# A change to a kernel

A Trainium2 kernel in raw Bass. Each change is traced through the code before it is run; then its result is given, and at the end why.

## The inputs

From the reference program:

~~~python
D_MODEL = 2048
BATCH = 1
SEQ = 256
DEPTH = 1
MIX_WIDTH = D_MODEL
CONV_WIDTH = MIX_WIDTH // 2
CONV_GROUPS = 8
CONV_K = 3
ATTN_WIDTH = MIX_WIDTH - CONV_WIDTH
N_DIFF_HEADS = 8
DIFF_DK = ATTN_WIDTH // N_DIFF_HEADS // 2
DIFF_DV = 2 * DIFF_DK
FFN_DIM = 5632
Q_BLOCK = 128
EPS = 1e-6
IN_COLS = 3 * CONV_WIDTH + 3 * ATTN_WIDTH
kernel_name = "hybrid_conv_diffattn_macaron_block"
_drawn_inputs = setup_inputs
def setup_inputs(seed: int = 0) -> dict:
    key = jax.random.key(seed)
    ks = jax.random.split(key, 20)
    f32 = jnp.float32
    def w(k, shape, fan_in):
        return jax.random.normal(k, shape, f32) * fan_in ** -0.5
    def gain(k, shape):
        return 1.0 + 0.05 * jax.random.normal(k, shape, f32)
    return {
        "x": jax.random.normal(ks[0], (BATCH, SEQ, D_MODEL), f32),
        "ffn1_norm": gain(ks[1], (DEPTH, D_MODEL)),
        "ffn1_w_gate": w(ks[2], (DEPTH, D_MODEL, FFN_DIM), D_MODEL),
        "ffn1_w_up": w(ks[3], (DEPTH, D_MODEL, FFN_DIM), D_MODEL),
        "ffn1_w_down": w(ks[4], (DEPTH, FFN_DIM, D_MODEL), FFN_DIM),
        "mix_norm": gain(ks[5], (DEPTH, D_MODEL)),
        "w_in": w(ks[6], (DEPTH, D_MODEL, IN_COLS), D_MODEL),
        "conv_w": w(ks[7], (DEPTH, CONV_K, CONV_WIDTH), CONV_K),
        "lambda_q1": 0.1 * jax.random.normal(ks[8], (DEPTH, DIFF_DK), f32),
        "lambda_k1": 0.1 * jax.random.normal(ks[9], (DEPTH, DIFF_DK), f32),
        "lambda_q2": 0.1 * jax.random.normal(ks[10], (DEPTH, DIFF_DK), f32),
        "lambda_k2": 0.1 * jax.random.normal(ks[11], (DEPTH, DIFF_DK), f32),
        "subln_w": gain(ks[12], (DEPTH, DIFF_DV)),
        "w_out": w(ks[13], (DEPTH, MIX_WIDTH, D_MODEL), MIX_WIDTH),
        "ffn2_norm": gain(ks[14], (DEPTH, D_MODEL)),
        "ffn2_w_gate": w(ks[15], (DEPTH, D_MODEL, FFN_DIM), D_MODEL),
        "ffn2_w_up": w(ks[16], (DEPTH, D_MODEL, FFN_DIM), D_MODEL),
        "ffn2_w_down": w(ks[17], (DEPTH, FFN_DIM, D_MODEL), FFN_DIM),
        "final_norm": gain(ks[18], (D_MODEL,)),
    }
def setup_inputs(seed=0):
    import zlib
    import numpy as np
    out = dict(_drawn_inputs(seed))
    spreads = {}
    factors = {'lambda_k1': 8.0, 'lambda_q2': 8.0, 'subln_w': 2.925, 'ffn2_norm': 3.661}
    for name, (base, spread) in spreads.items():
        noise = np.random.default_rng([zlib.crc32(name.encode()), seed]).standard_normal(out[name].shape)
        drawn = base * np.exp(spread * noise) if base else spread * noise
        out[name] = __import__('jax').numpy.asarray(drawn.astype(out[name].dtype))
    for name, factor in factors.items():
        out[name] = (out[name] * factor).astype(out[name].dtype)
    return out
~~~

## The kernel

This version passes the check below. Parts that the changes do not touch are left out, as marked.

~~~python
import concourse.bass as bass
from concourse import mybir
from contextlib import ExitStack
F32 = mybir.dt.float32
F32R = mybir.dt.float32r
I32 = mybir.dt.int32
ALU = mybir.AluOpType
ACT = mybir.ActivationFunctionType
P = 128
QUADS = 4
MOVED = 16 * QUADS * QUADS
D = 2048
SEQ = 256
# ... lines 14 to 18 left out
KD = D // P
# ... lines 20 to 27 left out
BT = W // P
# ... lines 29 to 31 left out
FILL = 2 * KF * SEQ - 2 * KD * SEQ - 5 * TT * W - BT * (SEQ + 2) - 5 * BT * SEQ - 12 * P - 2 * DV
# ... lines 33 to 40 left out
Q, K, V, B, C, X = range(6)
PAIRED = {Q: K, V: B}
PART = {Q: 3 * HALF, K: 4 * HALF, V: 5 * HALF, B: 0, C: HALF, X: 2 * HALF}
# ... lines 44 to 47 left out
G, U, P1, P2, P3, P4, P5, P6, P7 = "G", "U", "P1", "P2", "P3", "P4", "P5", "P6", "P7"
CHAIN = (P1, P5, P3, P6, P7)
# ... lines 50 to 70 left out
    after = LAST_AFTER if c == FIRST else CHAIN_AFTER.get((n, m), ())
    late = [(c, p, 0) for p in LATE] if c in LATE_AFTER else []
    for kind, extra, after in ((G, rest + late, REST_AFTER.get(n, ()) + LATE_AFTER.get(c, ())), (U, chain, after)):
# ... lines 74 to 79 left out
FORMS = [len(order) for order in FFN_ORDER]
# ... lines 81 to 84 left out
def mix_unit(u):
    if u in PAIRED:
        return (0, P1, 1, P5, 2, P3, 3, P6, 4, P7, P2, P4, 5)
    return tuple(range(CD - 2 if u in PAIRED.values() else CD))
MIX_ORDER = [(j, u, k) for j in range(J) for u in (Q, K, V, B, C, X) for k in mix_unit(u)]
MIX_AT = {form: f for f, form in enumerate(MIX_ORDER)}
# ... lines 91 to 94 left out
def mix_problem(j, u):
    return len(PAIRED) * j + (0 if u in (Q, K) else 1)
# ... lines 97 to 103 left out
CH_MIX = CH_FFN1 + FORMS[0]
CH_OUT = CH_MIX + MIX_FORMS
# ... lines 106 to 108 left out
BLOCK_FORMS |= {CH_MIX + f for f, (_, _, k) in enumerate(MIX_ORDER) if k in CHAIN + (P2, P4)}
# ... lines 110 to 137 left out
TB_X1 = 0
TB_XM = TB_X1 + 2 * XG
# ... lines 140 to 142 left out
COLS = COL_CONV + 3 * (HALF // P)
class Steps:
    def __init__(self, eng, sem):
        self.eng, self.sem, self.base, self.n = eng, sem, 0, 0
# ... lines 147 to 150 left out
def hybrid_block(nc, x_in, wg1, wu1, wd1, w_in, w_out, wg2, wu2, wd2, gf, columns, lambdas, out):
    ctx = ExitStack()
    with ctx:
        def sb(name, shape, dt=F32):
            return ctx.enter_context(nc.sbuf_tensor(name, shape, dt))
        def sem(name):
            return ctx.enter_context(nc.semaphore(name))
# ... lines 158 to 162 left out
        with ExitStack() as region:
            first_tiles = BT * (GROUPS - 3)
# ... lines 165 to 176 left out
        with ExitStack() as region:
            part("yT_hi_front", [P, BT, SEQ])
            mix_b12 = part("mix_b12", [P, KC, W])
            part("yT_hi_back", [P, KD - 2 * BT, SEQ])
            part("yT_lo_front", [P, BT, SEQ])
# ... lines 182 to 184 left out
        part_s = {u: sb(f"part{u}", [P, TT, W]) for u in (Q, K, V, B, C)}
        q_quads = sb("q_quads", [P, QUADS, BT, TT, 32])
        qT = sb("qT", [P, BT, SEQ])
        kT = sb("kT", [P, QUADS, BT, TT, 32])
        bT = sb("bT", [P, QUADS, BT, TT, 32])
        conv = sb("conv", [P, BT, SEQ])
# ... lines 191 to 194 left out
        upad = sb("upad", [P, BT, SEQ + 2])
# ... lines 196 to 205 left out
        xT_hi = sb("xT_hi", [P, KD, SEQ], F32R)
        xT_lo = sb("xT_lo", [P, KD, SEQ], F32R)
# ... lines 208 to 237 left out
        cols = sb("cols", [P, COLS])
        gcol = sb("gcol", [P, BT])
        cw = sb("cw", [P, 3, BT])
# ... lines 241 to 256 left out
        def in_quads(tile):
            return tile[:].rearrange("p t n -> p (t n)").rearrange("p (q k t i) -> p q k t i", q=4, k=BT, t=TT)
# ... lines 259 to 275 left out
        def form_in(c, p, q):
            b11, b12, b22 = blocks(c)
            return {P1: b11, P5: b12, P3: b22, P6: b22, P7: b11, P2: b12, P4: b12}[p][q]
        def late_form_in(p):
            return {L1: first_late_b11, L5: first_late_b12, L3: first_late_b22, L6: first_late_b22, L7: first_late_b11,
                    L2: first_late_b12, L4: first_late_b12}[p]
        def mix_form_in(p):
            return {P1: mix_b11, P5: mix_b12[:], P3: mix_b22[:], P6: mix_b22[:], P7: mix_b11, P2: mix_b12[:], P4: mix_b12[:]}[p]
        def halves(tiles):
            return [[tiles[:, KC * k:KC * k + KC, t * P:(t + 1) * P] for k in range(2)] for t in range(TT)]
        lam_rows = turn_in[:, 1, 0:4 * DK].rearrange("p (a d) -> p a d", a=4)
        bank = [ctx.enter_context(nc.psum_tensor(f"bank{i}", [P, W], F32)) for i in range(8)]
        T_LOW, T_HIGH = (4, 5), (6, 7)
        raw_loaded = [sem(f"raw_loaded{i}") for i in range(RING)]
        x_loaded = [sem(f"x_loaded{i}") for i in range(XG)]
        cols_loaded = sem("cols_loaded")
        lam_loaded = sem("lam_loaded")
        gfin_loaded = sem("gfin_loaded")
        x_half = sem("x_half")
        half_loaded = sem("half_loaded")
        half_hi = sem("half_hi")
        half_lo = sem("half_lo")
        b11_loaded = [sem(f"b11_loaded{q}") for q in range(2)]
        b12_loaded = [sem(f"b12_loaded{q}") for q in range(2)]
        b22_loaded = [sem(f"b22_loaded{q}") for q in range(2)]
        summed = [sem(f"summed{q}") for q in range(2)]
        token_sums = [sem(f"token_sums{q}") for q in range(2)]
        token_hi = [sem(f"token_hi{q}") for q in range(2)]
        token_lo = [sem(f"token_lo{q}") for q in range(2)]
        late_b11_loaded = sem("late_b11_loaded")
        late_b12_loaded = sem("late_b12_loaded")
        late_b22_loaded = sem("late_b22_loaded")
        late_summed = sem("late_summed")
        late_added = sem("late_added")
        snapped = sem("snapped")
        kept_added = sem("kept_added")
        x_stored = sem("x_stored")
        spare_ready = sem("spare_ready")
        hi_ready = sem("hi_ready")
        lo_ready = sem("lo_ready")
# ... lines 316 to 319 left out
        turned_hi = sem("turned_hi")
# ... lines 321 to 364 left out
        def _(sp):
            def load(f, w, pair, col):
                m = RAW_OF[f]
                if m >= RING:
                    sp.wait_ge(lo_ready, FORM_OF_RAW[m - RING] + 1)
                src = w[0].rearrange("(k p) n -> p k n", p=P)[:, KC * pair:KC * pair + KC, bass.ds(col, W)]
                sp.dma_start(raw[m % RING][:], src).then_inc(raw_loaded[m % RING], 16)
            def load_x(g, rows=x_in[0]):
                src = rows.rearrange("(t p) n -> p t n", p=P)[:, :, g * W:(g + 1) * W]
                sp.dma_start(x[:, :, g * W:(g + 1) * W], src).then_inc(x_loaded[g], 16)
            def load_block(to, loaded, src_of, pair):
                w, col = src_of
                src = w[0].rearrange("(k p) n -> p k n", p=P)[:, KC * pair:KC * pair + KC, col:col + W]
                sp.dma_start(to[:], src).then_inc(loaded, 16)
            def load_mix_b11(j, u):
                load_block(mix_b11, b11_loaded[0], (w_in, j * W + PART[u]), 0)
            def load_mix_b12(j, u):
                load_block(mix_b12, b12_loaded[0], (w_in, j * W + PART[PAIRED[u]]), 0)
            def load_mix_b22(j, u):
                load_block(mix_b22, b22_loaded[0], (w_in, j * W + PART[PAIRED[u]]), 1)
            def load_mix_b21(j, u):
                sp.wait_ge(summed[0], SUMS * mix_groups_before(j, u) + 2)
                load_block(mix_b12, b12_loaded[0], (w_in, j * W + PART[u]), 1)
            def feed_mix(j, u):
                for k in mix_unit(u):
                    if k in CHAIN + (P2, P4):
                        continue
                    load(CH_MIX + MIX_AT[j, u, k], w_in, skipped_chunks(u) + k, j * W + PART[u])
# ... lines 393 to 402 stand in the diff
                            sp.wait_ge(lo_ready, CH_MIX + MIX_AT[j, V, P4] + 1)
                            load_mix_b11(j + 1, Q)
                        if k == 3:
                            load_mix_b12(j + 1, Q)
                        if k == 5:
                            load_mix_b22(j + 1, Q)
            def feed(ch, ffn, wg, wu, wd):
                def gates(c):
                    return (wg, c * W) if c < GROUPS else (wd, 2 * (c - GROUPS) * W)
                def ups(c):
                    return (wu, c * W) if c < GROUPS else (wd, (2 * (c - GROUPS) + 1) * W)
                def block_free(c, p, q):
                    if c == FIRST:
                        sp.wait_ge(lo_ready, ch + AT[ffn, c - 2, P4, 1] + 1)
                        sp.wait_ge(chunk_used, ch + AT[ffn, c - 2, P7, 1] + 1)
                    elif c == LAST:
                        sp.wait_ge(chunk_used, ch + AT[ffn, FIRST, G, 0])
                        if q == 0:
                            sp.wait_ge(lo_ready, ch + AT[ffn, FIRST, {P7: L7, P4: L4}[p], 0] + 1)
                    elif problems(ffn, c - 1) > q:
                        sp.wait_ge(lo_ready, ch + AT[ffn, c - 1, p, q] + 1)
                def load_b11(c):
                    for q in range(problems(ffn, c)):
                        block_free(c, P7, q)
# ... lines 427 to 433 left out
                def load_b21(c, q):
                    sp.wait_ge(summed[q], SUMS * groups_before(ffn, c, q) + 2)
                    load_block(blocks(c)[1][q], b12_loaded[q], gates(c), problem_chunks(c, q)[1])
                def load_late_b11(c):
                    if c == FIRST:
                        sp.wait_ge(chunk_used, ch + AT[ffn, GROUPS - 1, U, 3] + 1)
                    else:
                        sp.wait_ge(lo_ready, ch + AT[ffn, LAST, P7, 0] + 1)
                    load_block(first_late_b11, late_b11_loaded, gates(c), problem_chunks(c, problems(ffn, c))[0])
                def load_late_b12(c):
                    if c == FIRST:
                        sp.wait_ge(chunk_used, ch + AT[ffn, FIRST, G, 0])
                    else:
                        sp.wait_ge(lo_ready, ch + AT[ffn, LAST, P4, 0] + 1)
                    load_block(first_late_b12, late_b12_loaded, ups(c), problem_chunks(c, problems(ffn, c))[0])
                def load_late_b22(c):
                    if c == FIRST:
                        sp.wait_ge(chunk_used, ch + AT[ffn, GROUPS - 1, P4, 0] + 1)
                    else:
                        sp.wait_ge(lo_ready, ch + AT[ffn, LAST, P6, 0] + 1)
                    load_block(first_late_b22, late_b22_loaded, ups(c), problem_chunks(c, problems(ffn, c))[1])
                def load_late_b21(c):
                    sp.wait_ge(late_summed, SUMS * late_before(ffn, c) + 2)
# ... lines 457 to 462 left out
                for k in range(RING if ch == CH_FFN1 else 0, CD):
                    gate(0, k)
                    if ch == CH_FFN2 and k == 5:
                        sp.wait_ge(chunk_used, CH_MIX)
# ... lines 467 to 470 left out
                for c in range(ROUNDS):
# ... lines 472 to 500 left out
                    elif n == 1 and m == 2:
                        load_b12(c + 1, 0)
                        sp.wait_ge(squares_ready, XG)
                        sp.wait_ge(turned, 2 * XG)
# ... lines 505 to 530 left out
                    elif m:
                        up(c, 1)
                        load_b12(c + 1, 0)
                        if ffn:
                            sp.wait_ge(x_stored, 16 * XG)
                        else:
                            sp.wait_ge(squares_ready, XG)
                            sp.wait_ge(turned, 2 * XG)
# ... lines 539 to 549 left out
                    else:
                        for k in range(1, plain_chunks(ffn, c)):
                            up(c, k)
                            if ch == CH_FFN1 and c == LAST and k == 11:
                                sp.wait_ge(kept_added, 2)
                                sp.wait_ge(chunk_used, ch + AT[ffn, LAST, P4, 1] + 1)
                                load_mix_b11(0, Q)
                                load_mix_b12(0, Q)
                            if ch == CH_FFN1 and c == LAST and k == 14:
                                sp.wait_ge(chunk_used, ch + AT[ffn, LAST, U, 5] + 1)
                                load_mix_b22(0, Q)
                    if c + 1 < ROUNDS:
                        last = plain_chunks(ffn, c + 1) - 1
                        for k in range(last):
# ... lines 564 to 579 left out
                            if c + 1 == FIRST and k == 7:
                                sp.wait_ge(lo_ready, ch + AT[ffn, FIRST, P4, 0] + 1)
                                load_x(0, rows)
                                load_x(1, rows)
                            if c + 1 == LAST and k == 7:
                                sp.wait_ge(chunk_used, ch + AT[ffn, LAST, P7, 1] + 1)
# ... lines 586 to 592 left out
            def first_chunk(w):
# ... lines 594 to 596 left out
                sp.dma_start(x[:, :, 0:h], rows[:, :, 0:h]).then_inc(x_half, 16)
                sp.dma_start(raw[0][:, 0], src[:, 0, 0:W]).then_inc(half_loaded, 16)
                sp.dma_start(x[:, :, h:W], rows[:, :, h:W]).then_inc(x_loaded[0], 16)
                sp.dma_start(raw[0][:, 1], src[:, 1, 0:W]).then_inc(raw_loaded[0], 16)
# ... lines 601 to 612 left out
            for j in range(J):
                for u in (Q, K, V, B, C, X):
# ... lines 615 to 617 left out
            for t in range(TT):
                for g in (1, 0, 3):
                    sp.wait_ge(scaled[g % 2], (t * XG + g) // 2 + 1)
                    cs = slice(g * W, (g + 1) * W)
                    sp.dma_start(out[0, t * P:(t + 1) * P, cs], x[:, t, cs]).then_inc(stored, 16)
            sp.wait_ge(stored, 16 * XG * TT)
        @block.tensor
        def _(pe):
            def unit(base, second, hi, lo, chunks, k, order=None, tiles=range(TT)):
                pe.wait_ge(lo_ready, base + k + 1)
# ... lines 628 to 642 left out
            def chunk(f, ffn, c, second, k, opens, ends, tiles=range(TT)):
                slot = f % RING
                hi, lo = (xT_hi, xT_lo) if c < GROUPS else (hT_hi, hT_lo)
# ... lines 646 to 659 left out
            def product(f, to, hi, lo, opens=False, seen=False, on_sums=True):
                pe.wait_ge(lo_ready, f + 1)
# ... lines 662 to 672 left out
            def mark_written(f, ffn, first):
                if ffn:
                    pe.wait_ge(squares_ready, 3 * XG)
                pe.wait_ge(lo_ready, f + 1)
                for t in range(TT):
                    pe.matmul(bank[first + t][:], xT_hi[:, 0, 0:P], w_hi[f % RING][:, 0], start=True, stop=True)
            def block_product(ch, pr, ffn, c, p, q):
# ... lines 680 to 682 left out
                hi, lo = (xT_hi, xT_lo) if c < GROUPS else (hT_hi, hT_lo)
                a_hi, a_lo = halves(hi[:, KC * k:KC * k + 2 * KC]), halves(lo[:, KC * k:KC * k + 2 * KC])
                s_hi, s_lo = (halves(s) for s in sums_of_tokens(c, q)[1:])
# ... lines 686 to 706 left out
                if p == P7:
# ... lines 708 to 714 left out
            def late_product(ch, pr, ffn, c, p):
                f, mine, other, added = ch + AT[ffn, c, p, 0], 4 * (c % 2), 4 * ((c + 1) % 2), LATE_SUMS * late_before(ffn, c)
                k = problem_chunks(c, problems(ffn, c))[0]
                a_hi, a_lo = halves(hT_hi[:, KC * k:KC * k + 2 * KC]), halves(hT_lo[:, KC * k:KC * k + 2 * KC])
                s_hi, s_lo = (halves(s) for s in ((late_s_hi, late_s_lo) if c == FIRST else (first_s_hi, first_s_lo)))
# ... lines 720 to 740 left out
            def mix_chunk(f, u, k):
                slot, on_sums, last = f % RING, u in PAIRED.values(), len(mix_unit(u)) - 1 if u not in PAIRED else CD - 3
                pe.wait_ge(lo_ready, f + 1)
                for t in range(TT):
                    acc = bank[2 * (u % 2) + t][:]
                    ts = slice(t * P, (t + 1) * P)
                    for kk in range(KC):
                        kt = KC * (skipped_chunks(u) + k) + kk
                        pe.matmul(acc, xT_hi[:, kt, ts], w_hi[slot][:, kk], start=(k == 0 and kk == 0 and not on_sums), stop=False,
                                  skip_group_check=on_sums)
                        pe.matmul(acc, xT_hi[:, kt, ts], w_lo[slot][:, kk], start=False, stop=False, skip_group_check=on_sums)
                        mm = pe.matmul(acc, xT_lo[:, kt, ts], w_hi[slot][:, kk], start=False, stop=(k == last and kk == KC - 1),
# ... lines 753 to 756 left out
            def mix_product(j, u, p):
                f, snaps = CH_MIX + MIX_AT[j, u, p], mix_snaps_before(j, u)
                a_hi, a_lo = halves(xT_hi[:, 0:2 * KC]), halves(xT_lo[:, 0:2 * KC])
                s_hi, s_lo = halves(first_s_hi), halves(first_s_lo)
# ... lines 761 to 771 left out
                if p == P7:
# ... lines 773 to 775 left out
                    product(f, 0, a_hi[0][1], a_lo[0][1])
                if p == P4:
                    product(f, 1, a_hi[1][1], a_lo[1][1])
            def first_unit():
                for kk in range(KC):
                    pe.wait_ge(half_hi if kk == 0 else hi_ready, 1)
                    if kk == 0:
                        pe.wait_ge(turned_hi, TB_X1 + 1)
                    for t in range(TT):
                        pe.matmul(bank[t][:], xT_hi[:, kk, t * P:(t + 1) * P], w_hi[0][:, kk], start=(kk == 0), stop=False)
                    if kk == 0:
                        pe.wait_ge(turned_lo, TB_X1 + 1)
                    for t in range(TT):
                        pe.matmul(bank[t][:], xT_lo[:, kk, t * P:(t + 1) * P], w_hi[0][:, kk], start=False, stop=False)
# ... lines 790 to 797 stand in the diff
                    pe.wait_ge(drained[second], pair * TT)
            def turn(src, banks, t, done):
                for b in range(2):
                    for kk in range(2):
                        blk = 2 * b + kk
                        mm = pe.transpose(bank[banks[b]][:, kk * SEQ + t * P:kk * SEQ + (t + 1) * P],
                                          src[:, t, blk * P:(blk + 1) * P], ident[:])
                    if t == TT - 1:
                        mm.then_inc(done, 1)
            def turn_drained(tb, pair, second):
                pe.wait_ge(turned_lo, tb)
                for t in range(TT):
                    pe.wait_ge(drained[second], pair * TT + t + 1)
                    turn(turn_in, T_HIGH, t, turned)
            def turn_half(b, g=0):
                banks = T_LOW if g % 2 == 0 else T_HIGH
                if g == 0:
                    pe.wait_ge(x_half if b == 0 else x_loaded[0], 16)
                for kk in range(2):
                    for t in range(TT):
                        mm = pe.transpose(bank[banks[b]][:, kk * SEQ + t * P:kk * SEQ + (t + 1) * P],
                                          x[:, t, g * W + (2 * b + kk) * P:g * W + (2 * b + kk + 1) * P], ident[:])
                mm.then_inc(turned, 1)
            def turn_x(g):
                if g >= 2:
                    pe.wait_ge(turned_lo, TB_X1 + 2 * (g - 1))
                pe.wait_ge(x_loaded[g], 16)
                for b in range(2):
                    turn_half(b, g)
            def feed_round(ch, pr, ffn, tbx, c, start=False, early=None):
                for g, kind, k in forms_of(ffn, c):
# ... lines 829 to 852 left out
                    if ffn and c == LAST and second and k == last - RING + 1:
                        for t in range(TT):
                            for kk in range(k, last + 1):
                                pe.wait_ge(lo_ready, ch + AT[ffn, c, kind, kk] + 1)
# ... lines 857 to 859 left out
                    pe.wait_ge(lo_ready, f + 1)
# ... lines 861 to 898 left out
            def head_out(hb, h, pair):
# ... lines 900 to 902 left out
                for t in range(TT):
                    for kt in range(t + 1):
                        mm = pe.matmul(bank[7][:, t * DV:(t + 1) * DV], attnT[:, (t + kt) * P:(t + kt + 1) * P],
                                       part_s[V][:, kt, h * DV:(h + 1) * DV], start=(kt == 0), stop=(kt == t))
                mm.then_inc(heads_ready, 1)
            def turn_head(hb, tb, h):
                pe.wait_ge(heads_scaled, hb + h + 1)
                pe.wait_ge(turned_lo, tb + h)
                for t in range(TT):
                    mm = pe.transpose(bank[4][:, t * P:(t + 1) * P], head[:, t], ident[:])
                mm.then_inc(turned, 1)
            pe.wait_ge(ident_ready, 2)
            for _ in range(WARM):
                pe.transpose(bank[7][:, 0:P], ident[:], ident[:])
# ... lines 917 to 922 stand in the diff
                    pe.wait_ge(drained[1], (PR_MIX + 3 * j + 2) * TT + t + 1)
                    turn(part_s[C], (5, 6), t, conv_turned)
            for j, u, k in MIX_ORDER:
                pair, hb, tb = PR_MIX + 3 * j, HJ * j, TB_HEAD + HJ * j
                if k in CHAIN + (P2, P4):
                    mix_product(j, u, k)
                    continue
                if k == 0 and u in PAIRED.values():
                    pe.wait_ge(snapped, mix_snaps_before(j, u) + 4)
                elif k == 0:
                    banks_free(pair + u // 2, u % 2)
                if u == Q and k == 0:
                    pe.wait_ge(turned_lo, TB_XM + 2 * (XG - 1))
                if u == Q and skipped_chunks(u) + k >= CD - 2:
                    pe.wait_ge(turned_lo, TB_XM + skipped_chunks(u) + k + 1)
                mix_chunk(CH_MIX + MIX_AT[j, u, k], u, k)
                if u == Q and k == 1 and j == 0:
                    turn_drained(TB_XM + 2 * (XG - 1), PR_DOWN1 + XG // 2 - 1, 1)
                if u == Q and k == 0 and j > 0:
# ... lines 942 to 964 left out
        def _(act):
# ... lines 966 to 971 left out
            def high_product(f, ffn, c, p, q):
# ... lines 973 to 979 left out
                else:
                    act.wait_ge(summed[q], SUMS * n + {P5: 1, P6: 2, P7: 3, P4: 4}[p])
# ... lines 982 to 998 left out
            def high_mix(f):
                j, u, p = MIX_ORDER[f] if f < MIX_FORMS else (J, Q, f - MIX_FORMS)
                if p not in CHAIN + (P2, P4):
                    high(CH_MIX + f)
# ... lines 1003 to 1010 left out
                else:
                    act.wait_ge(summed[0], SUMS * n + {P5: 1, P6: 2, P7: 3, P4: 4}[p])
                act.wait_ge(chunk_used, CH_MIX + f - RING + 1)
                act.activation(w_hi[(CH_MIX + f) % RING][:], mix_form_in(p), ACT.Copy).then_inc(hi_ready, 1)
            def keep_part(j, u, p):
                second = PAIRED[u]
                of, to = {P1: (3, part_s[u][:, 0]), P5: (2, part_s[second][:, 1]),
                          P6: (3, part_s[second][:, 0]), P7: (3, part_s[u][:, 1])}[p]
# ... lines 1019 to 1021 left out
                snapshot(to, of, CH_MIX + MIX_AT[j, u, p], scale=rstd[:, {P1: 0, P6: 0, P5: 1, P7: 1}[p]:][:, 0:1])
# ... lines 1023 to 1026 left out
            def split_x(tb, banks, gain, hi, k0, halves=range(2), whole=None):
                for b in halves:
                    act.wait_ge(turned, tb + b + 1)
                    if whole is not None:
                        for kk in range(2):
                            blk = 2 * b + kk
                            a = act.activation(whole[:, blk], bank[banks[b]][:, kk * SEQ:(kk + 1) * SEQ], ACT.Copy,
                                               scale=gain[:, blk:blk + 1])
                    for kk in range(2):
                        blk = 2 * b + kk
                        a = act.activation(hi[:, bass.ds(k0 + blk, 1), :].rearrange("p a n -> p (a n)"),
                                           bank[banks[b]][:, kk * SEQ:(kk + 1) * SEQ],
                                           ACT.Copy, scale=gain[:, blk:blk + 1])
                    a.then_inc(turned_hi, 1)
            def split_hidden(hid, c):
                act.wait_ge(hid_moved[hid // GROUPS], MOVED * (c + 1))
                act.activation(by_quads(hT_hi[:, bass.ds(BT * c, BT), :]), by_rows(turned_in), ACT.Copy).then_inc(hid_hi, 1)
            def split_first(g):
                split_x(TB_X1 + 2 * g, T_LOW if g % 2 == 0 else T_HIGH, cols[:, BT * g:BT * (g + 1)], xT_hi, BT * g,
                        whole=sums_of_tokens(1, XG - 1 - g)[0] if g >= 2 else None)
# ... lines 1047 to 1052 stand in the diff
                act.wait_ge(x_saved, 3 * XG + 1 + t)
                act.wait_ge(rstd_ready, 4 + t)
                for g in range(0, XG, 2):
                    cs = slice(g * W, (g + 1) * W)
                    act.activation(x[:, t, cs], x[:, t, cs], ACT.Copy, scale=rstd[:, t:t + 1]).then_inc(scaled[0], 1)
                act.wait_ge(scaled[0], (t + 1) * XG // 2)
                act.dma_start(out[0, t * P:(t + 1) * P, cs], x[:, t, cs]).then_inc(stored, 16)
            def squares(src, q, waits, junk, last=False):
                if not (isinstance(q, int) and q == 0):
                    act.wait_ge(sums_taken, q)
                for t in range(TT):
                    waits(t)
                    a = act.activation(junk[t], src[:, t], ACT.Square, accum_out=sq[:, t:t + 1])
# ... lines 1066 to 1079 left out
            def feed_round(ch, pr, ffn, norm, c, start=False, early=None):
# ... lines 1081 to 1105 left out
                def open_gate_lower():
                    snapshot(bank[4 * (nx % 2) + 1][:], 4 * (nx % 2) + 3, done(P7))
                for i, (g, kind, k) in enumerate(ahead_of(ffn, c)):
# ... lines 1109 to 1123 left out
                    if c == 0:
# ... lines 1125 to 1138 left out
                        if at == ((1, P7, 1) if m == 2 else (0, U, 7)):
# ... lines 1140 to 1147 left out
                    if c == FIRST:
# ... lines 1149 to 1161 left out
                        if at == (1, P7, 1):
# ... lines 1163 to 1165 left out
                    elif c == LAST:
                        if at == (0, G, 3):
                            squared(1)
                        if at == (0, G, 6):
                            act.wait_ge(chunk_used, ch + AT[ffn, LAST, P7, 0] + 1)
                            split_tokens(LAST, 0, late_token_use(ffn) + 1)
                        if at == (0, G, 14) and ffn == 0:
                            act.wait_ge(lo_ready, ch + AT[ffn, LAST, L7, 0] + 1)
# ... lines 1174 to 1183 left out
                    elif n == 2 and m == 2:
# ... lines 1185 to 1190 left out
                        if at == (1, P7, 0):
# ... lines 1192 to 1197 left out
                    elif n == 2:
# ... lines 1199 to 1202 left out
                        if at == (1, P7, 0):
# ... lines 1204 to 1210 left out
                    elif m == 2:
# ... lines 1212 to 1217 left out
                        if at == (1, P7, 0):
# ... lines 1219 to 1242 left out
            def split_last(tb, r):
                act.wait_ge(gcol_ready, r + XG)
                split_x(tb, T_HIGH, gcol, xT_hi, BT * (XG - 1))
            def split_block(r, g):
                act.wait_ge(gcol_ready, r + g + 1)
                act.wait_ge(block_moved, MOVED * (r * (XG - 1) // XG + g + 1))
                for b in range(BT):
                    a = act.activation(xT_hi[:, BT * g + b].rearrange("p (t q i) -> p t q i", t=TT, q=QUADS),
# ... lines 1251 to 1266 left out
                    act.activation(upad[:, 2 * b:2 * b + 2, 2:SEQ + 2], bank[5 + b][:].rearrange("p (a n) -> p a n", a=2),
                                   ACT.Copy).then_inc(conv_copied, 1)
            def split_conv(j):
                act.wait_ge(conv_ready, j + 1)
                act.activation(yT_hi[:, bass.ds(j * BT, BT), :], conv[:], ACT.Copy).then_inc(conv_hi, 1)
            def last_conv(k):
                if k == 0:
                    split_gated(J - 1)
                if k == 3:
                    split_conv(J - 1)
            act.dma_start(cols[:], columns).then_inc(cols_loaded, 16)
            act.dma_start(lam_rows, lambdas.rearrange("(o a) d -> o a d", o=1).broadcast_to([P, 4, DK]))\
               .then_inc(lam_loaded, 16)
            act.wait_ge(spare_ready, 1)
# ... lines 1281 to 1287 stand in the diff
            high(3)
            for c in range(ROUNDS):
                feed_round(CH_FFN1, PR_FFN1, 0, 1, c, start=(c == 0))
            act.wait_ge(lam_dots, 1)
            act.activation(lam_exp[:], lam_dot[:], ACT.Exp).then_inc(lam_exps, 1)
            for f, (j, u, k) in enumerate(MIX_ORDER):
                pair, hb, tb = PR_MIX + 3 * j, HJ * j, TB_HEAD + HJ * j
                if f == 1:
                    act.wait_ge(rstd_ready, 2)
                if k in (P1, P5, P6, P7):
                    keep_part(j, u, k)
                if u == C and k == CD - 1:
                    for t in range(TT):
                        unit_done(CH_MIX + MIX_AT[j, u, k] + 1, pair + u // 2, u % 2, t)
# ... lines 1302 to 1321 left out
                                    e = probs[:, c, t * P:t * P + (t + 1) * P]
                                    m = 2 * c + t
                                    a = act.activation(e, e, ACT.Exp, bias=negmax[:, m:m + 1], scale=SCALE,
                                                       accum_out=rowsum[:, m:m + 1])
                            a.then_inc(exps_done, 1)
                        if s == 5 * h + 4:
                            act.wait_ge(attn_turned, n)
                            act.activation(attnT[:], bank[7][:, 0:3 * P], ACT.Copy).then_inc(attn_copied, 1)
                high_mix(f + RING)
                if u == V and k == 2:
                    act.wait_ge(part_moved, MOVED * (3 * j + 1))
                    act.activation(by_quads(qT[:]), by_rows(q_quads[:]), ACT.Copy).then_inc(q_copied, 1)
                if u == Q and k == 1 and j == 0:
# ... lines 1335 to 1341 stand in the diff
                feed_round(CH_FFN2, PR_FFN2, 1, 3, c, early=(lambda: split_last(TURNED_X2, XG)) if c == 0 else None)
        @block.vector
        def _(dve):
            steps = Steps(dve, vector_step)
            link = steps.link
            def low(f, src=None):
                dve.wait_ge(hi_ready, f + 1)
                if src is None:
                    src = raw[RAW_OF[f] % RING]
                dve.tensor_tensor(w_lo[f % RING][:], src[:], w_hi[f % RING][:].bitcast(F32), ALU.subtract)\
                   .then_inc(lo_ready, 1)
            def low_mix(f):
                j, u, p = MIX_ORDER[f] if f < MIX_FORMS else (J, Q, f - MIX_FORMS)
                n = mix_groups_before(j, u)
                low(CH_MIX + f, mix_form_in(p) if p in CHAIN + (P2, P4) else None)
# ... lines 1357 to 1362 left out
                if p == P3:
                    dve.wait_ge(lo_ready, CH_MIX + f + 1)
                    dve.wait_ge(summed[0], SUMS * n + 1)
                    dve.tensor_tensor(mix_b22[:], mix_b22[:], mix_b12[:], ALU.subtract).then_inc(summed[0], 1)
                if p == 3 and u in PAIRED:
                    dve.wait_ge(lo_ready, CH_MIX + MIX_AT[j, u, P1] + 1)
                    dve.wait_ge(summed[0], SUMS * n + 2)
                    dve.tensor_tensor(mix_b11, mix_b22[:], mix_b11, ALU.subtract).then_inc(summed[0], 1)
                if p == P2:
                    dve.wait_ge(lo_ready, CH_MIX + f + 1)
                    dve.tensor_tensor(mix_b12[:], mix_b12[:], mix_b22[:], ALU.subtract).then_inc(summed[0], 1)
            def mix_tokens(ch):
                dve.wait_ge(turned_lo, TB_XM + 2)
                dve.tensor_tensor(first_s[:], xT_hi[:, 0:2 * KC].bitcast(F32), xT_lo[:, 0:2 * KC].bitcast(F32), ALU.add)\
# ... lines 1377 to 1384 left out
            def token_blocks(c, q, ch, ffn):
                s = sums_of_tokens(c, q)[0]
                k = KC * problem_chunks(c, q)[0]
                if c < GROUPS:
                    dve.wait_ge(turned_lo, (TB_X1, TB_X2)[ffn] + 2 * XG)
                    if ffn == 0:
                        dve.sem_inc(token_sums[q], 1)
                        return
                if c == FIRST:
                    dve.wait_ge(chunk_used, ch + AT[ffn, FIRST - 1, P7, 0] + 1)
# ... lines 1395 to 1397 left out
                hi, lo = (xT_hi, xT_lo) if c < GROUPS else (hT_hi, hT_lo)
                dve.tensor_tensor(s[:], hi[:, k:k + 2 * KC].bitcast(F32), lo[:, k:k + 2 * KC].bitcast(F32), ALU.add)\
                   .then_inc(token_sums[q], 1)
            def token_sum(c, q, n):
                (a11, a12), (a21, a22) = halves(sums_of_tokens(c, q)[0])
                dve.wait_ge(token_sums[q], 3 * n + 1)
                link(dve.tensor_tensor(a22, a21, a22, ALU.add))
                link(dve.tensor_tensor(a21, a11, a21, ALU.subtract))
                link(dve.tensor_tensor(a11, a22, a11, ALU.subtract))
                dve.tensor_tensor(a12, a12, a11, ALU.subtract).then_inc(token_sums[q], 2)
            def split_tokens(c, q, n):
                s, s_hi, s_lo = sums_of_tokens(c, q)
                dve.wait_ge(token_hi[q], n + 1)
                dve.tensor_tensor(s_lo[:], s[:], s_hi[:].bitcast(F32), ALU.subtract).then_inc(token_lo[q], 1)
            def split_first(g):
                split_x(TB_X1 + 2 * g, T_LOW if g % 2 == 0 else T_HIGH, cols[:, BT * g:BT * (g + 1)], xT_hi, xT_lo, BT * g)
# ... lines 1414 to 1419 stand in the diff
                for b in halves:
                    dve.wait_ge(turned_hi, tb + b + 1)
                    for kk in range(2):
                        blk = 2 * b + kk
                        tile = bass.ds(k0 + blk, 1)
                        v = dve.scalar_tensor_tensor(
                            out=lo[:, tile, :].rearrange("p a n -> p (a n)"), in0=bank[banks[b]][:, kk * SEQ:(kk + 1) * SEQ],
                            scalar=gain[:, blk:blk + 1], in1=hi[:, tile, :].rearrange("p a n -> p (a n)").bitcast(F32),
                            op0=ALU.mult, op1=ALU.subtract)
                    v.then_inc(turned_lo, 1)
            def turn_half(src, t):
                return dve.transpose(mid[:, :, :, t].rearrange("p j k i -> p k j i"),
                                     src[:, t].rearrange("p (k j i) -> p k j i", k=BT, j=QUADS))
            def turn_quads(src, done):
                for t in range(TT):
                    v = turn_half(src, t)
                v.then_inc(done, 1)
            def split_hidden(hid, c):
                dve.wait_ge(hid_hi, hid + c + 1)
                tiles = bass.ds(BT * c, BT)
# ... lines 1440 to 1455 left out
            def norm_factor(groups_before):
                dve.wait_ge(sums_taken, groups_before)
                inverse_root(nv[:], ssum[:], rstd[:], D)
                dve.sem_inc(rstd_ready, 1)
                link(dve.memset(ssum[:], 0.0))
            def finish(t):
# ... lines 1462 to 1467 left out
                dve.sem_inc(rstd_ready, 1)
# ... lines 1469 to 1482 left out
            def feed_round(ch, pr, ffn, c, start=False, early=None):
# ... lines 1484 to 1517 left out
                def late_sum(i):
# ... lines 1519 to 1523 left out
                    elif i == 1:
                        dve.wait_ge(lo_ready, ch + AT[ffn, c, L3, 0] + 1)
                        dve.wait_ge(late_summed, SUMS * n + 1)
                        v = dve.tensor_tensor(first_late_b22[:], first_late_b22[:], first_late_b12[:], ALU.subtract)
                    elif i == 2:
                        dve.wait_ge(lo_ready, ch + AT[ffn, c, L1, 0] + 1)
                        dve.wait_ge(late_summed, SUMS * n + 2)
                        v = dve.tensor_tensor(first_late_b11[:], first_late_b22[:], first_late_b11[:], ALU.subtract)
                    else:
                        dve.wait_ge(lo_ready, ch + AT[ffn, c, L2, 0] + 1)
# ... lines 1534 to 1550 left out
                def second_sum(q):
                    dve.wait_ge(lo_ready, ch + AT[ffn, nx, P3, q] + 1)
                    dve.wait_ge(summed[q], SUMS * groups_before(ffn, nx, q) + 1)
                    dve.tensor_tensor(b22[q][:], b22[q][:], b12[q][:], ALU.subtract).then_inc(summed[q], 1)
                def third_sum(q):
                    dve.wait_ge(lo_ready, ch + AT[ffn, nx, P1, q] + 1)
                    dve.wait_ge(summed[q], SUMS * groups_before(ffn, nx, q) + 2)
                    dve.tensor_tensor(b11[q][:], b22[q][:], b11[q][:], ALU.subtract).then_inc(summed[q], 1)
                def fourth_sum(g, q):
                    _, b12, b22 = blocks(g)
                    dve.wait_ge(lo_ready, ch + AT[ffn, g, P2, q] + 1)
# ... lines 1562 to 1576 left out
                def turn_upper():
                    dve.wait_ge(drained[1], (pr + c) * TT)
                    turn_half(turn_in, 0)
                def turn_lower():
                    turn_half(turn_in, 1).then_inc(hid_turned, 1)
# ... lines 1582 to 1831 left out
            def split_last(tb):
                split_x(tb + 2 * (XG - 1), T_HIGH, gcol, xT_hi, xT_lo, BT * (XG - 1))
            def split_block(tb, g):
                for b in range(BT):
                    if b % 2 == 0:
                        dve.wait_ge(turned_hi, tb + 2 * g + b // 2 + 1)
                    for t in range(TT):
                        ts = slice(t * P, (t + 1) * P)
                        v = dve.scalar_tensor_tensor(
                            out=xT_lo[:, BT * g + b, ts].rearrange("p (q i) -> p q i", q=QUADS), in0=turned_in[:, :, b, t],
                            scalar=gcol[:, b:b + 1], op0=ALU.mult, op1=ALU.subtract,
                            in1=xT_hi[:, BT * g + b, ts].bitcast(F32).rearrange("p (q i) -> p q i", q=QUADS))
# ... lines 1844 to 1868 left out
            def convolve(j, tap):
# ... lines 1870 to 1872 left out
                for b in range(BT):
# ... lines 1874 to 1879 left out
            def times_b(j):
                dve.wait_ge(part_moved, MOVED * (3 * j + 3))
                link(dve.tensor_tensor(by_quads(conv[:]), by_quads(conv[:]), by_rows(bT[:]), ALU.mult))
                dve.sem_inc(conv_ready, 1)
            def split_conv(j):
                dve.wait_ge(conv_hi, j + 1)
                dve.sem_inc(conv_free, 1)
                tiles = bass.ds(j * BT, BT)
# ... lines 1888 to 1895 left out
                    split_conv(J - 1)
            def lambda_dots():
                dve.wait_ge(lam_loaded, 16)
                for n in range(2):
                    link(dve.tensor_tensor_reduce(lam_rows[:, 2 * n], lam_rows[:, 2 * n], lam_rows[:, 2 * n + 1], 1.0, 0.0,
                                                  ALU.mult, ALU.add, lam_dot[:, n:n + 1]))
                dve.sem_inc(lam_dots, 1)
                link(dve.tensor_scalar(sub_col[:], cols[:, COL_SUB:COL_SUB + 1], 1.0 - LAMBDA_INIT, None, ALU.mult))
            dve.memset(spare[:], 0.0).then_inc(spare_ready, 1)
            link(dve.memset(ssum[:], 0.0))
            dve.wait_ge(cols_loaded, 16)
            dve.wait_ge(turned, 1)
            for k in range(2):
                v = dve.tensor_scalar(xT_hi[:, k], bank[T_LOW[0]][:, k * SEQ:(k + 1) * SEQ], cols[:, k:k + 1], None, ALU.mult)
# ... lines 1910 to 1916 stand in the diff
            low(3)
            for c in range(ROUNDS):
                feed_round(CH_FFN1, PR_FFN1, 0, c, start=(c == 0))
            norm_factor(2 * XG)
            dve.memset(upad[:, :, 0:2], 0.0).then_inc(conv_free, 1)
            dve.wait_ge(lam_exps, 1)
            link(dve.tensor_tensor(neg_lam[:], lam_exp[:, 1:2], lam_exp[:, 0:1], ALU.subtract))
            link(dve.tensor_scalar(neg_lam[:], neg_lam[:], -LAMBDA_INIT, None, ALU.add))
            dve.wait_ge(mask_ready, 3)
            for f, (j, u, k) in enumerate(MIX_ORDER):
                pair, hb, tb = PR_MIX + 3 * j, HJ * j, TB_HEAD + HJ * j
                if f + 1 == MIX_FORMS or MIX_ORDER[f + 1][1] != u:
                    if u == X:
                        dve.wait_ge(drained[0], (pair + 3) * TT)
                        for t in range(TT):
                            unit_done(CH_MIX + f + 1, pair + 2, 1, t)
# ... lines 1933 to 1935 left out
                    elif u != C:
                        dve.wait_ge(snapped, mix_snaps_before(j, u) + 4)
                        for t in range(TT):
                            unit_done(CH_MIX + f + 1, pair + u // 2, u % 2, t)
# ... lines 1940 to 1979 left out
                                v = dve.scalar_tensor_tensor(out=attn[:, cs], in0=probs[:, 1, cs], scalar=rneg[:, t:t + 1],
                                                             in1=attn[:, cs], op0=ALU.mult, op1=ALU.add)
                            v.then_inc(attn_ready, 1)
                low_mix(f + RING)
                if u == Q and k == 1 and j == 0:
                    split_last(TB_XM)
                if u in (K, V, C) and k == 0:
                    n = (K, V, C).index(u)
                    dve.wait_ge(drained[(u - 1) % 2], (pair + (u - 1) // 2 + 1) * TT)
                    if 3 * j + n > 0:
                        dve.wait_ge(part_moved, MOVED * (3 * j + n))
                    turn_quads(part_s[u - 1], part_turned)
                if u == Q and k in (3, 4, 5) and j > 0:
# ... lines 1993 to 1999 stand in the diff
                feed_round(CH_FFN2, PR_FFN2, 1, c, early=(lambda: split_last(TB_X2)) if c == 0 else None)
        @block.gpsimd
        def _(pool):
            pool.memset(ident[:], 0.0).then_inc(ident_ready, 1)
            pool.wait_ge(ident_ready, 1)
            pool.affine_select(out=ident[:], in_=ident[:], compare_op=ALU.not_equal, fill=1.0, base=0,
                               pattern=[[-1, P]], channel_multiplier=1).then_inc(ident_ready, 1)
            pool.memset(mask[:], 0.0).then_inc(mask_ready, 1)
            pool.wait_ge(mask_ready, 1)
            for n, b in enumerate((0, 2)):
                m = mask[:, b * P:(b + 1) * P]
                pool.affine_select(out=m, in_=m, compare_op=ALU.is_ge, fill=MASKED, base=0,
                                   pattern=[[-1, P]], channel_multiplier=1).then_inc(mask_ready, 1)
# ... lines 2013 to 2021 left out
            def save(pr, tb, gain, r):
                for g in range(XG):
                    n = (XG - 1) * r + g + 1
                    pool.wait_ge(turned_lo, tb + 2 * g)
                    pool.tensor_copy(gcol[:], cols[:, gain + BT * g:gain + BT * g + BT]).then_inc(gcol_ready, 1)
# ... lines 2027 to 2044 left out
            pool.sem_inc(x_saved, 1)
            move_hidden(0)
            save(PR_DOWN1, TB_XM, COL_GM, 0)
            taps = cols[:, COL_CONV:COLS].rearrange("p (k a) -> p k a", k=3)
            for j in range(J):
                move_parts(j)
                pool.wait_ge(conv_free, j + 1)
                pool.tensor_copy(cw[:], taps[:, :, j * BT:(j + 1) * BT]).then_inc(cw_ready, 1)
# ... lines 2053 to 2095 left out
~~~

## The check

Each version is built for the chip and then run in the instruction-level simulator with its race detector on. The run must end, and the outputs must be finite and agree with the reference within bounds. A version can fail by a data race, a semaphore race, a deadlock, NaN or inf, wrong values, a read of memory that it has not written, or a refusal by the build. The simulator fills memory that was never written with NaN and refuses most reads of bytes that still belong to an earlier tile. The race detector takes semaphore waits and drains, with what follows from them, as order. Queue order serves between TensorE's matmuls and transposes, except in the row-tile case below; on another engine it does not order a compute instruction's write after an earlier compute instruction's read, whatever the distance. It also counts as data races, when nothing orders them, two engines on one PSUM bank and 32-partition quadrant, reads included; two matmuls from different row tiles of one tiling mode into one bank and quadrant; and two Pool instructions in which different Q7 cores both read or both write the same 16 partitions, the cores being counted from each operand's start partition. A wait on an engine's compute instruction covers its earlier compute instructions. Most reads of SBUF or PSUM bytes last written under another tensor's name are refused, padding included.

## Change 1, to the kernel above

~~~diff
--- before.py
+++ after.py
@@ -393,10 +393,12 @@
                     if u in (K, B) and k == 0:
                         load_mix_b21(j, {K: Q, B: V}[u])
                     if u == K and k == 3:
+                        sp.wait_ge(lo_ready, CH_MIX + MIX_AT[j, Q, P7] + 1)
+                        load_mix_b11(j, V)
+                    if u == K and k == 4:
                         sp.wait_ge(lo_ready, CH_MIX + MIX_AT[j, Q, P4] + 1)
-                        load_mix_b11(j, V)
                         load_mix_b12(j, V)
-                    if u == K and k == 4:
+                    if u == K and k == 5:
                         load_mix_b22(j, V)
                     if u == X and j + 1 < J:
                         if k == 1:
@@ -790,8 +792,6 @@
                     pe.wait_ge(half_lo if kk == 0 else lo_ready, 1)
                     for t in range(TT):
                         mm = pe.matmul(bank[t][:], xT_hi[:, kk, t * P:(t + 1) * P], w_lo[0][:, kk], start=False, stop=False)
-                    if kk == 0:
-                        turn_half(1)
                 mm.then_inc(chunk_used, 1)
             def banks_free(pair, second):
                 if not (isinstance(pair, int) and pair == 0):
@@ -917,6 +917,7 @@
             turn_half(0)
             for _ in range(5):
                 pe.transpose(bank[7][:, 0:P], ident[:], ident[:])
+            turn_half(1)
             feed_forward(CH_FFN1, PR_FFN1, 0, TB_X1, True)
             def turn_gated(j):
                 for t in range(TT):
@@ -1047,6 +1048,7 @@
             def first_high():
                 act.wait_ge(half_loaded, 16)
                 act.activation(w_hi[0][:, 0], raw[0][:, 0], ACT.Copy).then_inc(half_hi, 1)
+                split_x(TB_X1, T_LOW, cols[:, 0:BT], xT_hi, 0, halves=(1,))
                 act.wait_ge(raw_loaded[0], 16)
                 act.activation(w_hi[0][:, 1], raw[0][:, 1], ACT.Copy).then_inc(hi_ready, 1)
             def scale_last(t):
@@ -1281,7 +1283,6 @@
             act.activation(spare_out[:], spare[:], ACT.Silu)
             act.wait_ge(cols_loaded, 16)
             first_high()
-            split_x(TB_X1, T_LOW, cols[:, 0:BT], xT_hi, 0, halves=(1,))
             high(1)
             split_first(1)
             high(2)
@@ -1335,7 +1336,7 @@
                     split_last(TURNED_XM, 0)
                 if u == Q and k == 0 and j > 0:
                     split_gated(j - 1)
-                if u == K and k == 2 and j > 0:
+                if u == K and k == 4 and j > 0:
                     split_conv(j - 1)
             project(CH_OUT, PR_OUT, 2 * XG, XG, last_conv)
             for c in range(ROUNDS):
@@ -1414,6 +1415,7 @@
             def first_low():
                 dve.wait_ge(half_hi, 1)
                 dve.tensor_tensor(w_lo[0][:, 0], raw[0][:, 0], w_hi[0][:, 0].bitcast(F32), ALU.subtract).then_inc(half_lo, 1)
+                split_x(TB_X1, T_LOW, cols[:, 0:BT], xT_hi, xT_lo, 0, halves=(1,))
                 dve.wait_ge(hi_ready, 1)
                 dve.tensor_tensor(w_lo[0][:, 1], raw[0][:, 1], w_hi[0][:, 1].bitcast(F32), ALU.subtract).then_inc(lo_ready, 1)
             def split_x(tb, banks, gain, hi, lo, k0, halves=range(2)):
@@ -1910,7 +1912,6 @@
             v.then_inc(turned_hi, 1)
             split_x(TB_X1, T_LOW, cols[:, 0:BT], xT_hi, xT_lo, 0, halves=(0,))
             first_low()
-            split_x(TB_X1, T_LOW, cols[:, 0:BT], xT_hi, xT_lo, 0, halves=(1,))
             low(1)
             split_first(1)
             low(2)
@@ -1993,7 +1994,7 @@
                     convolve(j - 1, k - 3)
                 if u == K and k == 1 and j > 0:
                     times_b(j - 1)
-                if u == K and k == 3 and j > 0:
+                if u == V and k == 1 and j > 0:
                     split_conv(j - 1)
             project(CH_OUT, PR_OUT, 2 * XG, XG, last_conv)
             for c in range(ROUNDS):
~~~

### Trace

1. The diff in order:
 - SP, `feed_mix`: the load of `mix_b11` for V waits only for Q's P7. `mix_b12` moves to K's k == 4 behind the P4 wait, and `mix_b22` moves to k == 5.
 - PE, `first_unit`: `turn_half(1)` leaves the kk == 0 trip. It writes bank 5 and increments `turned`.
 - PE start: `turn_half(1)` now stands after the five warming transposes, ahead of `feed_forward`.
 - ACT `first_high`: `split_x(..., halves=(1,))` stands between `half_hi` and `hi_ready`. It reads bank 5, writes `xT_hi` tiles 2 and 3 and increments `turned_hi`. The later call is removed.
 - ACT: `split_conv(j - 1)` moves from K k == 2 to k == 4.
 - DVE `first_low`: `split_x` of half 1 stands between `half_lo` and `lo_ready`. The later call is removed.
 - DVE: `split_conv(j - 1)` moves from K k == 3 to V k == 1.

2. `mix_b11`: can the V load overwrite bytes still being read? `mix_form_in` names it for P1 and P7 only. The third sum at p == 3 rewrites it before P7, since Q's order is 0, P1, 1, P5, 2, P3, 3, P6, 4, P7, P2, P4, 5. `low` for P7 runs after `hi_ready` for P7, so `lo_ready` at P7 + 1 covers both the ACT and DVE readings. The printed P2 sum reads `mix_b12` and `mix_b22`, not `mix_b11`. Closed on the printed lines; lines 1357 to 1362 are left out.

3. `mix_b12` and `mix_b22`: the wait for P4 + 1 precedes both on the same queue, and the P2 sum precedes P4's low part. K's unit is `range(CD - 2)`. `last` for K is CD - 3, and with KD = 16 and two tiles per chunk CD is 8, so k runs 0 to 5 and k == 5 exists. The load at k == 5 is issued before V's own raw loads, and nothing in K needs it. The later position closes no printed cycle.

4. PE start. `turn_half(0)` waits for `x_half`, writes bank 4 and raises `turned` to 1. The added `turn_half(1)` waits for `x_loaded[0]` at 16, writes bank 5 with four transposes and raises `turned` to 2. SP issues that load without waiting for a compute engine in the printed lines, so PE is not stuck. Bank 5 is not used by `first_unit`, whose matmuls go to banks 0 and 1.

5. What ordered the old `turn_half(1)`? In `first_unit` at kk == 0, PE had already executed `pe.wait_ge(turned_hi, TB_X1 + 1)` and `pe.wait_ge(turned_lo, TB_X1 + 1)`, values of 1. So `turned` could reach 2 only after `turned_hi` had reached 1. The new position has neither wait ahead of it.

6. Who increments `turned_hi` first? DVE does `dve.wait_ge(cols_loaded, 16)`, `dve.wait_ge(turned, 1)`, two `tensor_scalar` instructions from bank 4 into `xT_hi` tiles 0 and 1, then `v.then_inc(turned_hi, 1)`. ACT's half 1 does `act.wait_ge(turned, tb + b + 1)`, which is 2, writes tiles 2 and 3 and does `a.then_inc(turned_hi, 1)`. Both start from 0.

7. Question: is ACT's increment still after DVE's? ACT's chain is `spare_ready` ≥ 1, `cols_loaded` ≥ 16, `half_loaded` ≥ 16, the `w_hi[0][:, 0]` activation, then `turned` ≥ 2. `spare_ready` comes from a DVE memset that stands before the two `tensor_scalar` instructions, so it orders nothing about them. `half_loaded` and `cols_loaded` are DMA completions. `turned` = 2 comes from PE, which has now waited for `x_half` and `x_loaded[0]` but not for DVE's result. The Trainium skill's overview states that the engines run independently and synchronize only through semaphores. No chain leads from DVE's increment to ACT's.

8. Consequence for the waits. PE's `pe.wait_ge(turned_hi, TB_X1 + 1)` needs 1. It was meant for DVE's increment, which covers tile 0, but ACT's increment for tiles 2 and 3 can meet it. The following `pe.matmul(bank[t][:], xT_hi[:, kk, ...])` with kk = 0 could then read tile 0 before DVE wrote it. DVE's own `dve.wait_ge(turned_hi, tb + b + 1)` for b = 0 also asks for 1, and ACT's increment can meet it too while DVE's writes are in flight. The value-2 wait for half 1 still needs both increments and is sound.

9. Could another wait save PE? `half_hi` is ACT's activation of weights and precedes ACT's split. The `turned_lo` wait comes only after the first pair of matmuls. Neither closes step 8. Usual timing favours DVE, since bank 4 is ready earlier, but the check asks for order, not likelihood.

10. DVE and ACT placement otherwise. DVE's half 1 waits for `turned_hi` ≥ 2, and ACT produces it before waiting for `raw_loaded[0]`. DVE then waits for `hi_ready` ≥ 1, which ACT gives next. No cycle. Bank 5 is read by DVE only after ACT's reading completes, and the operands are the previous ones.

11. Convolution. `times_b(j - 1)` stays at K k == 1 and gives `conv_ready`. ACT's split at K k == 4 waits for it and raises `conv_hi`. DVE's split at V k == 1 waits for `conv_hi`, then increments `conv_free`. Pool reaches its `conv_free` wait for trip j after `move_parts(j)`, whose last input is turned at C k == 0, beyond V k == 1. The next `convolve` into `conv` is in `last_conv`, called from `project(CH_OUT, ...)`. No printed cycle or early reuse appears; parts of these bodies are left out.

12. Weighing: the `mix_b11` load and the convolution moves close on printed lines. The lost order between the two first increments of `turned_hi` holds on every build, because it is a missing edge. The wait for 1 is ambiguous between DVE and ACT, which is a semaphore race. A data race on `xT_hi` tile 0 is its secondary form, and a read of memory not yet written would need an actual late DVE write. The forecast is a report on `turned_hi`.

Verdict before the run: it fails with a semaphore race (chance of passing: 5 in 100).

### Result

The version failed with a semaphore race.

~~~text
SemaphoreRace: Activation (I-10295) increments semaphore 145:turned_hi from 1 to 2 and is not ordered after DVE (I-13456)'s wait for it >= 1, which can be met by DVE (I-13454) (incremented it to 1) and also by this update: on hardware the wait may pass after either.
~~~

## Trying a fix

Steps 7 and 8 found this: the Activation update taking `145:turned_hi` from 1 to 2 is the moved half-1 `split_x`, unordered after DVE I-13454. ACT must wait for that first increment itself; holding PE's `turn_half(1)` instead would delay the transposes the change brought forward.

~~~diff
--- before.py
+++ after.py
@@ -1049,4 +1049,5 @@
                 act.wait_ge(half_loaded, 16)
                 act.activation(w_hi[0][:, 0], raw[0][:, 0], ACT.Copy).then_inc(half_hi, 1)
+                act.wait_ge(turned_hi, TB_X1 + 1)
                 split_x(TB_X1, T_LOW, cols[:, 0:BT], xT_hi, 0, halves=(1,))
                 act.wait_ge(raw_loaded[0], 16)
~~~

With the wait, only DVE can raise `turned_hi` to 1, and ACT's increment to 2 follows the increment that both DVE's and PE's waits count. DVE reaches it after `cols_loaded` and `turned` ≥ 1, neither of which needs ACT beyond its earlier DMA issue, so no cycle forms. The remaining risk is a second fault in the block loads or the convolution moves, whose bodies are partly left out; the printed lines show none, so a pass is likely. Chance of passing: 89 in 100.

The patched version passed the check.

The pass confirms the missing order. It does not test the load and convolution hunks alone, and the patched version was not run on a chip. The patch cures the fault and keeps every hunk of the change. It gives up only the overlap of ACT's half 1 with DVE's two `tensor_scalar` instructions. The same wait on PE, before the moved `turn_half(1)`, would also supply the order, but would hold back the transposes.

## Why change 1 failed

An increment that a wait for at least a count did not count is safe if it comes after the wait, or after the increments that the wait counted. Before the change the second held: PE ran `turn_half(1)` inside `first_unit`, behind its own wait for DVE's first increment, so `turned` at 2 carried that order to ACT.

On a chip the engines synchronize only through semaphores, as the Trainium skill's overview states. If ACT came first, PE could read tile 0 too early. Timing likely hides this; not run.

The trace in hindsight. Steps 5 to 8 decided it: step 5 found two waits that no longer precede `turn_half(1)`, step 7 found no chain from DVE to ACT, and step 8 named DVE's wait for 1, the one in the message. Of the two waits in step 5, the one on `turned_hi` was enough by itself, since it follows the increment that DVE's wait counts.

The secondary data race on `xT_hi` tile 0 is not reported; the patched version orders it away. That version keeps the `mix_b11` load and the `split_conv` moves, so the doubts of steps 2, 3 and 11, which leaned partly on left-out lines, are settled for the check. The timing remark in step 9 is a guess.

To carry over. When a producer is moved ahead of waits on its queue, list what those waits ordered for its consumers, and where two engines increment one semaphore, check that the later increment is still ordered after the earlier one, or else after each wait that the earlier one is meant to meet. The patched version does not order ACT's increment after PE's wait for 1 or after DVE's, only after the DVE increment that both waits count, and that is enough.
